# A change to a kernel

A Trainium2 kernel in raw Bass. Each change is traced through the code before it is run; then its result is given, and at the end why.

## The inputs

From the reference program:

~~~python
D_MODEL = 1024
BATCH = 1
SEQ = 1024
DEPTH = 1
DEC_BATCH = 8
DEC_SEQ = 8
PAST_LEN = 256
PAGE_SIZE = 128
N_META = 16
HEAD_DIM = 64
D_ATT = D_MODEL // 2
N_HEADS = D_ATT // HEAD_DIM
D_SSM = D_MODEL // 4
SSM_GROUP = 16
N_SSM_GROUPS = D_SSM // SSM_GROUP
SSM_STATE = 64
D_POOL = D_MODEL // 4
POOL_WINDOWS = (2, 4, 8, 16)
POOL_GROUP = D_POOL // len(POOL_WINDOWS)
POOL_BUF = max(POOL_WINDOWS) - 1
D_IN = 3 * D_ATT + N_HEADS + D_SSM + D_POOL
Q_BLOCK = 128
SCALE = HEAD_DIM ** -0.5
N_EXPERTS = 16
N_EXPERT_GROUPS = 4
EXPERTS_PER_GROUP = N_EXPERTS // N_EXPERT_GROUPS
TOP_K = 2
D_EXPERT = D_MODEL // 4
ALPHA = (2 * DEPTH) ** 0.25
BETA = (8 * DEPTH) ** -0.25
LN_EPS = 1e-5
NEG_INF = -1e30
DT_MIN = 1e-3
DT_MAX = 1e-1
kernel_name = 'hybrid_fox_s5_pool_moe_step'
~~~

The reference program's inputs, by name, type and shape:

~~~text
x_prompt: float32 [1, 1024, 1024]
x_sample: float32 [8, 8, 1024]
cache_k: float32 [20, 1, 128, 8, 64]
cache_v: float32 [20, 1, 128, 8, 64]
cache_logf: float32 [20, 1, 128, 8]
page_table: int32 [8, 2]
state_ssm_re: float32 [8, 1, 16, 64]
state_ssm_im: float32 [8, 1, 16, 64]
state_pool: float32 [8, 1, 15, 256]
meta_tokens: float32 [16, 1024]
ln0_g: float32 [1024]
ln0_b: float32 [1024]
w_in: float32 [1, 1024, 2056]
b_forget: float32 [1, 8]
ssm_lam_re: float32 [1, 16, 64]
ssm_lam_im: float32 [1, 16, 64]
ssm_log_dt: float32 [1, 16]
ssm_b_re: float32 [1, 16, 64, 16]
ssm_b_im: float32 [1, 16, 64, 16]
ssm_c_re: float32 [1, 16, 16, 64]
ssm_c_im: float32 [1, 16, 16, 64]
ssm_d: float32 [1, 256]
w_glu: float32 [1, 256, 256]
b_glu: float32 [1, 256]
w_pool: float32 [1, 4, 64, 64]
s_pool: float32 [1, 256]
w_out: float32 [1, 1024, 1024]
ln1_g: float32 [1, 1024]
ln1_b: float32 [1, 1024]
w_router: float32 [1024, 16]
b_router: float32 [16]
w_gate: float32 [1, 16, 1024, 256]
w_up: float32 [1, 16, 1024, 256]
w_down: float32 [1, 16, 256, 1024]
ln2_g: float32 [1, 1024]
ln2_b: float32 [1, 1024]
~~~

## The kernel

This version passes the check below. Parts that the changes do not touch are left out, as marked.

~~~python
import math
from contextlib import ExitStack, contextmanager
import concourse.bass as bass
from concourse import mybir
F32 = mybir.dt.float32
I32 = mybir.dt.int32
ALU = mybir.AluOpType
ACT = mybir.ActivationFunctionType
AX = mybir.AxisListType.X
P = 128
D = 1024
KD = D // P
SEQ, META = 1024, 16
NPR = META + SEQ
BS, TS = 8, 8
NSA = BS * TS
TOK = NPR + NSA
NT = (TOK + P - 1) // P
TP = NT * P
# ... lines 20 to 34 left out
E, EG, DE = 16, 4, 256
MAIN, REM = 128, 32
CAP = MAIN + REM
NOV = 2 * TOK // (CAP + 1)
ALPHA = 2 ** 0.25
EPS = 1e-5
# ... lines 41 to 47 left out
        self.eng, self.sem, self.n = eng, sem, 0
    def __call__(self, ins):
        self.n += 1
        ins.then_inc(self.sem, 1)
        self.eng.wait_ge(self.sem, self.n)
def bcast_rows(ap, n):
# ... lines 54 to 59 stand in the diff
TURN_HI = 6.28125
TURN_LO = 2 * math.pi - TURN_HI
PI_IN = 3.1415925
def hybrid_step(nc, A, O):
    ctx = ExitStack()
    with ctx:
        def sb(name, shape, dt=F32):
            return ctx.enter_context(nc.sbuf_tensor(name, shape, dt))
        made = []
        def sem(name):
            made.append(nc.alloc_semaphore(name=name))
            return made[-1]
        @contextmanager
        def phase():
            made.clear()
            with ExitStack() as mem:
                with nc.Block() as block:
                    yield mem, block
            nc.clear_and_free_semaphores(list(made))
            nc.all_engine_barrier()
        duo = [ctx.enter_context(nc.psum_tensor(f"banks{2 * i}_{2 * i + 1}", [P, 1024], F32)) for i in range(4)]
        bank = [duo[i // 2][:, 512 * (i % 2):512 * (i % 2) + 512] for i in range(8)]
        score_slot = duo[0:2]
# ... lines 83 to 89 stand in the diff
        cum = sb("cum", [H, TP])
        ncum = sb("ncum", [H, TP])
        qs_T = sb("qs_T", [P, H // 2, NSA])
        ks_T = sb("ks_T", [P, H // 2, NSA])
        ones_col = sb("ones_col", [P, 1])
# ... lines 95 to 101 stand in the diff
            n = math.prod(shape)
            return arena[:, at:at + n], at + n
        o = 0
        a_, o = carve(o, 2, TP)
# ... lines 106 to 126 left out
        vflat = v_tok[:, :, :].rearrange("p t n -> p (t n)")
# ... lines 128 to 143 left out
        with phase() as (mem, block):
            def tmp(name, shape):
                return mem.enter_context(nc.sbuf_tensor(name, shape, F32))
# ... lines 147 to 193 left out
            s_o1 = sem("m_out_logf_a")
# ... lines 195 to 201 left out
            UNITS = [("wu", w_u, 0), ("wu", w_u, 1), ("wp", w_p, 0), ("wp", w_p, 1)]
# ... lines 203 to 291 left out
            def _(pe):
# ... lines 293 to 303 left out
                def project(c, u):
                    key, w, m = UNITS[u]
# ... lines 306 to 382 left out
                def take(c, u):
                    n = 4 * c + u
                    act.wait_ge(s_mm, n + 1)
                    m, (c0, cn) = UNITS[u][2], CHUNKS[c]
                    src = bank[2 + n % 2]
                    if u < 2:
                        S.copy(uT[:, m, c0:c0 + cn], src[:, 0:cn]).then_inc(s_free, 1)
                        return
                    pn = min(cn, NPR - c0)
                    ins = S.copy(line[:, m, PBUF + c0:PBUF + c0 + pn], src[:, 0:pn])
                    if c0 + cn > NPR:
                        ins = S.copy(
                            line[:, m, PBUF + NPR:LINE].rearrange("p (b r) -> p b r", b=BS)[:, :, PBUF:PBUF + TS],
                            src[:, pn:pn + NSA].rearrange("p (b r) -> p b r", b=BS))
                    ins.then_inc(s_free, 1)
# ... lines 398 to 443 left out
                def gain(t):
                    s = t % XSL
                    dve.wait_ge(s_cen, t + 1)
                    V.tensor_tensor(xin[s], xin[s], gb[:, 0, :], ALU.mult).then_inc(s_gained, 1)
# ... lines 448 to 791 left out
        with phase() as (mem, block):
# ... lines 793 to 871 left out
            def _(act):
                act.wait_ge(s_ld["bg"], 16)
                n = 0
                for m in range(2):
                    for c0, cn in CHUNKS_T:
# ... lines 877 to 879 left out
                        nc.scalar.activation(gate[n % 2][:, 0:cn], bank[4 + n % 2][:, 0:cn], ACT.Sigmoid,
                                             bias=bg[:, m:m + 1]).then_inc(s_gs, 1)
# ... lines 882 to 884 left out
                for m in range(2):
                    for c0, cn in CHUNKS_T:
                        act.wait_ge(s_pm, n + 1)
                        nc.scalar.activation(mixT[:, 6 + m, c0:c0 + cn], bank[6 + n % 2][:, 0:cn], ACT.Copy,
                                             scale=spc[:, m:m + 1]).then_inc(s_pc, 1)
# ... lines 890 to 957 left out
        with phase() as (mem, block):
            def tmp(name, shape):
                return mem.enter_context(nc.sbuf_tensor(name, shape, F32))
# ... lines 961 to 1050 left out
            s_dg = sem("a_diagonals_ready")
# ... lines 1052 to 1061 left out
            s_fill = [sem(f"a_unused_rows_filled{n}") for n in range(2)]
# ... lines 1063 to 1086 left out
            def _(sp):
# ... lines 1088 to 1093 left out
                                 ).then_inc(s_nb[i % 2], 16)
                rows(0)
# ... lines 1096 to 1108 stand in the diff
                    k0 = turned[i - 1, NT - 1, 0] + 3 if i else 2
                    k1 = turned[i - 1, NT - 1, 1] + 1 if i else 1
                    sp.wait_ge(s_cp[0], k0)
                    sp.wait_ge(s_cp[1], k1)
                    sp.dma_start(kp[0:8 * P, cols].rearrange("(t p) n -> p t n", p=P), k_tok[:, 0:8, :]).then_inc(s_ko[0], 16)
                    sp.dma_start(kp[8 * P:NPR, cols], k_tok[0:META, 8, :]).then_inc(s_ko[1], 16)
                    sp.dma_start(ks[:, cols], k_tok[META:META + NSA, 8, :]).then_inc(s_ko[2], 16)
# ... lines 1116 to 1119 left out
                for n in range(2):
                    sp.wait_ge(s_fill[n], fills[n])
                sp.wait_ge(s_woa, 16)
            @block.tensor
            def _(pe):
# ... lines 1125 to 1138 left out
                def project(i, u):
                    key, w = (("k", wk_s), ("q", wq_s))[u // 3]
# ... lines 1141 to 1176 left out
                def weigh(i, t, bl, u):
# ... lines 1178 to 1183 left out
                    at = (t % 4) * P if t < NT - 1 else 0
# ... lines 1185 to 1245 left out
            def _(act):
                S = nc.scalar
                taken = [0]
                def exps(i, t, h):
# ... lines 1250 to 1254 left out
                    S.activation(row, row, ACT.Exp, bias=mx[0:q, 2 * t + h, len(parts(t)) - 1:len(parts(t))], scale=-1.0,
                                 accum_out=lsum[0:q, 2 * t + h:2 * t + h + 1]).then_inc(s_ex, 1)
# ... lines 1257 to 1410 left out
        wsel = sb("wsel", [P, NT, 2])
        slot_i = sb("slot_i", [P, NT, 2], I32)
# ... lines 1413 to 1415 left out
        ov_cur = sb("ov_cur", [P, 1])
        ov_idx = sb("ov_idx", [P, 2], I32)
        slotf = sb("slotf", [P, NT, 2])
        ov_of = sb("ov_of", [P, NT, 2])
        ov_t = sb("ov_t", [P, 2])
        dump = sb("dump", [P, 2])
        with phase() as (mem, block):
# ... lines 1423 to 1454 left out
            at = BS * 320
# ... lines 1456 to 1480 left out
            sel = small(NT * 2, E).rearrange("p (t c) e -> p t c e", c=2)
            scr = small(NT * 2, E).rearrange("p (t c) e -> p t c e", c=2)
# ... lines 1483 to 1496 left out
            gcol = mem.enter_context(nc.sbuf_tensor("gcol", [P, 2, KD], F32))
            gsum = mem.enter_context(nc.sbuf_tensor("gsum", [P, 2, E], F32))
            pick = mem.enter_context(nc.sbuf_tensor("pick", [P, E], F32))
            shift_l = mem.enter_context(nc.sbuf_tensor("shift_l", [P, NT, E], F32))
            ln = [mem.enter_context(nc.sbuf_tensor(f"ln1_st{s}", [P, 20], F32)) for s in range(3)]
            DW = KD * DE
# ... lines 1503 to 1527 stand in the diff
                return e + e // 4
            B_HT, B_LG, B_SC, B_K, B_PT, B_OUT = 2, 4, 5, (6, 7), 6, 7
            LO, RK, TOT = 128, 192, 320
# ... lines 1531 to 1576 left out
            s_sct = sem("t_rows_scattered")
            s_tb = sem("t_overflow_table")
            s_oi = sem("o_index_ready")
            s_oq = sem("o_index_chain")
            s_of = sem("o_output_taken")
            s_ox = sem("o_rows_turned")
            s_oc = sem("o_rows_copied")
# ... lines 1584 to 1588 left out
            s_oA = sem("o_output_low")
            s_oD = sem("o_output_high")
# ... lines 1591 to 1597 left out
            s_xg = [sem(f"e_rows_loaded{n}") for n in range(2)]
            s_xr = sem("e_rest_rows_loaded")
# ... lines 1600 to 1606 left out
            s_yA = sem("e_output_low")
            s_yD = sem("e_output_high")
# ... lines 1609 to 1627 stand in the diff
                with eng.Fori(0, 1) as any_:
                    with eng.If(any_ < n):
# ... lines 1630 to 1634 left out
            def _(sp):
                sp.dma_start(ptab[:, :], A["page_table"].rearrange("(a b) j -> a (b j)", a=1)).then_inc(s_tab, 16)
                sp.dma_start(w_oh[1], A["w_out"][0].rearrange("(k p) n -> p k n", p=P)[:, :, 512:D]).then_inc(s_wob, 16)
                def load_x(t):
                    sp.dma_start(h_all[:, t, :], x_park[t]).then_inc(s_x[t], 16)
# ... lines 1640 to 1674 left out
                def load_down(e):
                    if e >= 5:
                        sp.wait_ge(s_dn, out_no(4 * ((e - 5) // 4) + 3) + 2)
                    sp.dma_start(w_dn[e % 5].rearrange("p (j d) -> p j d", j=2), down_src[e]).then_inc(s_dw[e % 5], 16)
# ... lines 1679 to 1688 stand in the diff
                def store(e):
                    sp.wait_ge(s_yA, out_no(e) + 1)
                    sp.wait_ge(s_yD, out_no(e) + 1)
                    sp.dma_start(y_park[e * CAP:e * CAP + MAIN, :], ys[e % 2]).then_inc(s_yo[e % 2], 16)
                def store_rest(g):
                    sp.wait_ge(s_yA, out_no(4 * g + 3) + 2)
                    sp.wait_ge(s_yD, out_no(4 * g + 3) + 2)
                    for n in range(4):
                        at = (4 * g + n) * CAP + MAIN
                        sp.dma_start(y_park[at:at + REM, :], yr[REM * n:REM * (n + 1), :]).then_inc(s_yr, 16)
# ... lines 1699 to 1751 left out
                def body(i):
# ... lines 1753 to 1755 left out
                    sp.dma_start(w_dn[2], gate_src[bass.ds(e, 1), :, :].rearrange("a p n -> p (a n)")).then_inc(s_ow, 16)
                    sp.dma_start(w_dn[3], up_src[bass.ds(e, 1), :, :].rearrange("a p n -> p (a n)")).then_inc(s_ow, 16)
                    sp.dma_start(w_dn[4].rearrange("p (j d) -> p j d", j=2),
                                 down_src[bass.ds(e, 1), :, :, :].rearrange("a p j d -> p (a j) d")).then_inc(s_ow, 16)
                def done(n):
                    sp.wait_ge(s_od, n * NT + 1)
                    sp.sem_inc(s_hold, 1)
                overflow(sp, lambda: None, body, done)
# ... lines 1764 to 1770 stand in the diff
                        sp.dma_start(yp[t * P - META:(t + 1) * P - META, :], h_all[:, t, :]).then_inc(s_o[s], 16)
                    else:
                        sp.dma_start(yp[t * P - META:SEQ, :], h_all[0:META, t, :]).then_inc(s_o[s], 16)
                        sp.dma_start(O["y_sample"].rearrange("b t d -> (b t) d"),
                                     h_all[META:META + NSA, t, :]).then_inc(s_o[s], 16)
                for s in range(SLOTS):
                    sp.wait_ge(s_o[s], 16 * len(range(s, NT, SLOTS)) + (16 if s == (NT - 1) % SLOTS else 0))
            @block.tensor
            def _(pe):
# ... lines 1780 to 1853 left out
                def scores(d):
# ... lines 1855 to 1859 left out
                    for n in range(7):
                        for i in range(2):
                            b = 2 * d + i
                            rows, at = slice(64 * i, 64 * i + 64), (0, 64 * i)
# ... lines 1864 to 1892 left out
                def turn_outputs(d):
                    pe.wait_ge(s_wo, d + 1)
                    for a in range(4):
                        last = T.transpose(bank[B_PT][:, a * P:(a + 1) * P], wo_s[:, a * P:(a + 1) * P], ident[:, :])
                    last.then_inc(s_ot, 1)
                def waited():
                    pe.sem_inc(s_holdp, 1)
                def body(i):
                    pe.wait_ge(s_ow, i * 48 + 48)
# ... lines 1902 to 1907 stand in the diff
                                                   h_all[:, t, 4 * half + k::KD], ident[:, :])
                        last.then_inc(s_ox, 1)
                        pe.wait_ge(s_oc, n * 2 + 2)
                        waited()
# ... lines 1912 to 1919 left out
                        pe.wait_ge(s_oA, n + 1)
                        pe.wait_ge(s_oD, n + 1)
                        waited()
                        for half in range(2):
                            for j in range(2):
                                last = T.matmul(bank[6 + half], hid[5][:, j, 0:P],
                                                w_dn[4][:, j * D + 512 * half:j * D + 512 * half + 512],
                                                start=(j == 0), stop=(j == 1))
                        last.then_inc(s_od, 1)
                def turn_rows(no, src):
                    for half in range(2):
# ... lines 1931 to 1937 stand in the diff
                        for k in range(KD):
                            last = T.matmul(bank[2 * (e % 2) + which][:, CAP * j:CAP * (j + 1)],
                                            w_gu[e % 2][:, DW * which + k * DE + j * P:DW * which + k * DE + (j + 1) * P],
                                            xall[:, e % 5, k, :], start=(k == 0), stop=(k == KD - 1))
                    return last
                def down(e):
                    pe.wait_ge(s_hid, e + 1)
                    pe.wait_ge(s_dw[e % 5], 16 * (e // 5 + 1))
                    if e >= 1:
                        pe.wait_ge(s_yA, out_no(e))
                        pe.wait_ge(s_yD, out_no(e))
# ... lines 1949 to 2005 left out
                for e in range(E):
# ... lines 2007 to 2015 left out
                    if e % 4 == 3 and e + 1 < E:
                        g = e // 4 + 1
                        pe.wait_ge(s_xr, 64 * (g + 1))
                        turn_rows(5 * g, xr)
                    if e + 1 < E:
                        pe.wait_ge(s_xg[(e + 1) % 2], 16 * ((e + 1) // 2 + 1))
# ... lines 2022 to 2026 left out
                pe.wait_ge(s_yA, out_no(E - 1) + 2)
                pe.wait_ge(s_yD, out_no(E - 1) + 2)
# ... lines 2029 to 2031 left out
                def done(n):
                    pe.wait_ge(s_oA, n * NT + 1)
# ... lines 2034 to 2053 stand in the diff
                def centre(t):
                    s = t % 3
                    act.wait_ge(s_var, t + 1)
                    S.activation(ln[s][:, 15:16], ln[s][:, 14:15], ACT.Sqrt).then_inc(s_std, 1)
                    act.wait_ge(s_nb, t + 1)
                    act.wait_ge(s_ht, 2 * t + 2)
                    S.activation(h_all[:, t, :], h_all[:, t, :], ACT.Identity, bias=ln[s][:, 17:18],
                                 scale=ln[s][:, 16:17]).then_inc(s_cen, 1)
# ... lines 2062 to 2083 left out
                for t in range(NT):
# ... lines 2085 to 2101 left out
                    if dec and t % 2 == 0:
# ... lines 2103 to 2105 left out
                        S.activation(pr_, bank[B_SC][:, 0:NK], ACT.Exp, bias=st[:, 0:1],
                                     accum_out=st[:, 1:2]).then_inc(s_ex, 1)
# ... lines 2108 to 2116 left out
                def copy_rest(g):
                    for half in range(2):
                        act.wait_ge(s_xt, 2 * 5 * g + half + 1)
                        src = bank[4 + half].rearrange("p (k n) -> p k n", k=4)
                        for n in range(4):
# ... lines 2122 to 2130 stand in the diff
                    act.wait_ge(s_gt, e + 1)
                    if e >= 2:
                        act.wait_ge(s_hid, e - 1)
                    S.activation(sil[e % 2], bank[2 * (e % 2)][:, 0:2 * CAP], ACT.Silu).then_inc(s_si, 1)
                    if e >= 5 and e % 4 == 1:
# ... lines 2136 to 2142 stand in the diff
                        copy_rows(e + 1)
# ... lines 2144 to 2180 stand in the diff
                chain = Link(pool, s_pc)
                imp = dict(allow_small_or_imprecise_dtypes=True)
# ... lines 2183 to 2202 left out
                chain(G.iota(dump[:, :], [[1, 2]], base=E * CAP + 2 * TP, channel_multiplier=2, **imp))
                def scatter(b):
                    pool.wait_ge(s_sl, b + 1)
                    pool.wait_ge(s_h, BATCH[b][1])
                    for t in range(*BATCH[b]):
                        rows = min(P, TOK - t * P)
# ... lines 2209 to 2215 stand in the diff
                    G.tensor_tensor(h_all[:, t, :], h_all[:, t, :], gb[:, 1, :], ALU.add).then_inc(s_h, 1)
                    if t == 5:
                        scatter(0)
                    if t == 7:
# ... lines 2220 to 2225 stand in the diff
                        n = i * NT + t
                        pool.wait_ge(s_oA, n + 2)
                        pool.sem_inc(s_holdg, 1)
                        pool.wait_ge(s_oD, n + 2)
# ... lines 2230 to 2232 left out
                        for c in range(2):
                            G.indirect_dma_start(out=y_park,
                                                 out_offset=bass.IndirectOffsetOnAxis(ap=ov_idx[:, c:c + 1], axis=0),
                                                 in_=ys[0], in_offset=None).then_inc(s_oy, 16)
# ... lines 2237 to 2263 stand in the diff
                chain = Link(dve, s_v)
                def residual(t):
# ... lines 2266 to 2268 left out
                    V.scalar_tensor_tensor(h_all[:, t, :], h_all[:, t, :], ALPHA, duo[0][:, :], ALU.mult, ALU.add).then_inc(s_res, 1)
                def measure(t):
# ... lines 2271 to 2275 left out
                    V.tensor_scalar_add(ln[s][:, 14:15], ln[s][:, 13:14], EPS).then_inc(s_var, 1)
# ... lines 2277 to 2319 left out
                def tt(o_, a, b, op):
                    chain(V.tensor_tensor(o_, a, b, op))
                def inner(x, n):
                    return x.unsqueeze(len(x.shape)).to_broadcast(list(x.shape) + [n])
                def outer(x, n):
                    return x.unsqueeze(1).to_broadcast([P, n, x.shape[1]])
                def choose(b):
                    t0, t1 = BATCH[b]
                    n = t1 - t0
                    ts = slice(t0, t1)
# ... lines 2330 to 2360 left out
                    tt(both[:, ts, :], sel[:, ts, 0, :], sel[:, ts, 1, :], ALU.add)
                    V.tensor_tensor(both[:, ts, :], both[:, ts, :], inner(valid[:, ts], E), ALU.mult).then_inc(s_both, 1)
                    tt(scr[:, ts, :, :], sel[:, ts, :, :], aff[:, ts, :].unsqueeze(2).to_broadcast([P, n, 2, E]), ALU.mult)
                    chain(V.tensor_reduce(wsel[:, ts, :], scr[:, ts, :, :], AX, ALU.add))
# ... lines 2365 to 2370 stand in the diff
                    ts = slice(t0, t1)
                    dve.wait_ge(s_rk, b + 1)
                    for t in range(t0, t1):
                        at = TOT + (t - t0) * E
                        tt(prior[:, t + 1, :], prior[:, t, :], bank[B_LG][:, at:at + E], ALU.add)
# ... lines 2376 to 2384 left out
                    V.tensor_copy(slot_i[:, ts, :], slotf[:, ts, :]).then_inc(s_sl, 1)
# ... lines 2386 to 2453 left out
                gained(NT - 1)
                shift_logits(NT - 1)
# ... lines 2456 to 2470 stand in the diff
                    dve.wait_ge(s_up, e + 1)
                    V.tensor_tensor(hid[e % 6].rearrange("p j n -> p (j n)"), sil[e % 2],
                                    bank[2 * (e % 2) + 1][:, 0:2 * CAP], ALU.mult).then_inc(s_hid, 1)
# ... lines 2474 to 2532 stand in the diff
        "s_pool", "w_out", "ln1_g", "ln1_b", "w_router", "b_router", "w_gate", "w_up", "w_down", "ln2_g", "ln2_b"]
_OUTS = [("y_prompt", (1, SEQ, D)), ("y_sample", (BS, TS, D)),
# ... lines 2535 to 2548 left out
    for name, shape in _OUTS:
# ... lines 2550 to 2553 left out
~~~

## The check

Each version is built for the chip and then run in the instruction-level simulator with its race detector on. The run must end, and the outputs must be finite and agree with the reference within bounds. A version can fail by a data race, a semaphore race, a deadlock, NaN or inf, wrong values, a read of memory that it has not written, or a refusal by the build. The simulator fills memory that was never written with NaN and refuses most reads of bytes that still belong to an earlier tile. The race detector takes semaphore waits and drains, with what follows from them, as order. Queue order serves between TensorE's matmuls and transposes, except in the row-tile case below; on another engine it does not order a compute instruction's write after an earlier compute instruction's read, whatever the distance. It also counts as data races, when nothing orders them, two engines on one PSUM bank and 32-partition quadrant, reads included; two matmuls from different row tiles of one tiling mode into one bank and quadrant; and two Pool instructions in which different Q7 cores both read or both write the same 16 partitions, the cores being counted from each operand's start partition. A wait on an engine's compute instruction covers its earlier compute instructions. Most reads of SBUF or PSUM bytes last written under another tensor's name are refused, padding included.

## Change 1, to the kernel above

~~~diff
--- before.py
+++ after.py
@@ -54,6 +54,7 @@
     return ap.rearrange("(a w) -> a w", a=1).to_broadcast([n, ap.shape[0]])
 SSMN = 64
 AR = 21120
+HW = D + E
 (LRE, LIM, LDT, DT, LRDT, LRDT4, MAG, MAG4, COS0, SIN0, KT, KT2, ANG, ANG2, COS, SIN,
  T0, T1, NR, DEN, GR, GI) = range(22)
 ROUND = 1.5 * 2 ** 23
@@ -83,7 +84,8 @@
         ctx.enter_context(nc.allow_non_contiguous_dma(reason="small parameter vectors"))
         ident = sb("ident", [P, P])
         causal = sb("causal", [P, P])
-        xT = sb("xT", [P, KD, TP])
+        rowbuf = sb("rowbuf", [P, NT * HW])
+        xT = rowbuf[:, 0:KD * TP].rearrange("p (k t) -> p k t", k=KD)
         mixT = sb("mixT", [P, KD, TP])
         v_tok = sb("v_tok", [P, NT, DA])
         gb = sb("gb", [P, 2, D])
@@ -95,7 +97,7 @@
         arena = sb("arena", [P, AR])
         x_park = nc.dram_tensor("x_park", (NT, P, D), F32).ap()
         gate_sums = nc.dram_tensor("gate_sums", (2, H, TP), F32).ap()
-        x_slots = nc.dram_tensor("x_slots", (E * CAP + 2 * TP, D), F32).ap()
+        x_slots = nc.dram_tensor("x_slots", (E * CAP + 2 * TP, HW), F32).ap()
         y_park = nc.dram_tensor("y_park", (E * CAP + 2 * TP + 2 * P, D), F32).ap()
         LINE = PBUF + NPR + BS * (PBUF + TS)
         def carve(at, *shape, names=""):
@@ -1096,13 +1098,12 @@
                 rows(1)
                 wo = A["w_out"][0].rearrange("(k p) n -> p k n", p=P)
                 sp.dma_start(w_oh[0], wo[:, :, 0:512]).then_inc(s_woa, 16)
-                fill = xT[:, :, :].rearrange("p k t -> p (k t)")
                 for n, (dst, r0, span) in enumerate(((x_slots, 0, E * CAP // 2), (x_slots, E * CAP // 2, E * CAP // 2),
                                                      (y_park, E * CAP, TP), (y_park, E * CAP + TP, TP + 2 * P))):
                     for r in range(r0, r0 + span, 4 * P):
                         nr = min(4 * P, r0 + span - r)
                         sp.dma_start(dst[r:r + nr, :].rearrange("(p a) d -> p (a d)", p=P),
-                                     fill[:, 0:nr * D // P]).then_inc(s_fill[n % 2], 16)
+                                     rowbuf[:, 0:nr * dst.shape[1] // P]).then_inc(s_fill[n % 2], 16)
                         fills[n % 2] += 16
                 for i in range(4):
                     cols = slice(i * P, i * P + P)
@@ -1503,25 +1504,34 @@
             w_gu = [vflat[:, 0:2 * DW], arena[:, 0:2 * DW]]
             w_dn = [arena[:, 2 * DW + DW * n:2 * DW + DW * (n + 1)] for n in range(5)]
             at = 7 * DW
-            xg = [arena[:, at + D * n:at + D * (n + 1)] for n in range(2)]
-            xr = arena[:, at + 2 * D:at + 3 * D]
-            ys = [arena[:, at + D * (3 + n):at + D * (4 + n)] for n in range(2)]
-            yr = arena[:, at + 5 * D:at + 6 * D]
-            sil = [arena[:, at + 6 * D + 2 * CAP * n:at + 6 * D + 2 * CAP * (n + 1)] for n in range(2)]
-            assert at + 6 * D + 4 * CAP <= AR
+            xg = [arena[:, at + HW * n:at + HW * (n + 1)] for n in range(2)]
+            xr = arena[:, at + 2 * HW:at + 3 * HW]
+            at += 3 * HW
+            ys = [arena[:, at + D * n:at + D * (n + 1)] for n in range(2)]
+            yr = arena[:, at + 2 * D:at + 3 * D]
+            assert at + 3 * D <= AR
             mall = mixT[:, :, :].rearrange("p k t -> p (k t)")
             xall = mall[:, 0:5 * KD * CAP].rearrange("p (s k n) -> p s k n", s=5, k=KD)
             at = 5 * KD * CAP
             hid = [mall[:, at + 2 * CAP * n:at + 2 * CAP * (n + 1)].rearrange("p (j n) -> p j n", j=2) for n in range(6)]
+            at += 6 * 2 * CAP
+            sil = [mall[:, at + 2 * CAP * n:at + 2 * CAP * (n + 1)] for n in range(2)]
+            at += 4 * CAP
+            wcol, wrest = mall[:, at:at + E], mall[:, at + E:at + E + E // 4]
+            assert at + E + E // 4 <= KD * TP
+            ov_w2 = mem.enter_context(nc.sbuf_tensor("ov_w2", [P, 2], F32))
+            ov_w = mem.enter_context(nc.sbuf_tensor("ov_w", [P, 1], F32))
             gate_src = A["w_gate"][0].rearrange("e (p k) f -> e p (k f)", p=P)
             up_src = A["w_up"][0].rearrange("e (p k) f -> e p (k f)", p=P)
             down_src = A["w_down"][0].rearrange("e (j p) d -> e p j d", p=P)
-            h_all = xT[:, :, :].rearrange("p k t -> p (k t)").rearrange("p (t d) -> p t d", d=D)
+            h_row = rowbuf[:, :].rearrange("p (t d) -> p t d", d=HW)
+            h_all = h_row[:, :, 0:D]
+            gates_of = h_row[:, :, D:HW]
             SLOTS = 8
-            ya = [arena[:, D * s:D * (s + 1)] for s in range(SLOTS)]
-            yb = [arena[:, D * (SLOTS + s):D * (SLOTS + s + 1)] for s in range(SLOTS)]
-            dg = [[vflat[:, P * (2 * t + c):P * (2 * t + c + 1)] for c in range(2)] for t in range(NT)]
-            st2 = [mem.enter_context(nc.sbuf_tensor(f"ln2_st{s}", [P, 20], F32)) for s in range(SLOTS)]
+            junk = [[arena[:, D * (2 * t + n):D * (2 * t + n + 1)] for n in range(2)] for t in range(NT)]
+            TAKEN = ("rest0", 0, 1, "rest1", 2, 3, 4, "rest2", 5, 6, 7, 8, "rest3", 9, 10, 11, 12, 13, 14, 15)
+            taken_no = {w: n + 1 for n, w in enumerate(TAKEN)}
+            st2 = [mem.enter_context(nc.sbuf_tensor(f"ln2_st{s}", [P, 8], F32)) for s in range(SLOTS)]
             def turn_no(e):
                 return e + e // 4 + 1
             def out_no(e):
@@ -1609,19 +1619,23 @@
             s_yo = [sem(f"e_output_stored{n}") for n in range(2)]
             s_yr = sem("e_rest_stored")
             s_g2 = [sem(f"f_gain_shift{n}") for n in range(2)]
-            s_ya = [sem(f"f_first_rows{s}") for s in range(SLOTS)]
-            s_yb = [sem(f"f_second_rows{s}") for s in range(SLOTS)]
-            s_dg = sem("f_weights_on_diagonals")
-            s_w1 = sem("f_rows_weighted")
-            s_sum = sem("f_summed")
-            s_v2 = sem("f_vector_chain")
+            s_wc = sem("e_row_weights_taken")
+            s_al = sem("e_stream_scaled")
+            s_ya = [sem(f"f_first_rows_added{t}") for t in range(NT)]
+            s_yb = [sem(f"f_second_rows_added{t}") for t in range(NT)]
+            s_p1 = sem("f_row_sums")
+            s_nm = sem("f_negated_means")
+            s_p2 = sem("f_square_sums")
             s_var2 = sem("f_variance")
             s_std2 = sem("f_std")
-            s_nb2 = sem("f_bias")
-            s_cen2 = sem("f_centred")
-            s_gn2 = sem("f_gained")
-            s_y = sem("f_output_ready")
+            s_v2 = sem("f_vector_chain")
+            s_o1 = sem("f_centred_and_gained")
+            s_rs = sem("f_inverse_std")
+            s_yv = sem("f_ready_by_vector")
+            s_yp = sem("f_ready_by_pool")
             s_o = [sem(f"f_output_stored{s}") for s in range(SLOTS)]
+            LATE = (5, 7)
+            EARLY = tuple(t for t in range(NT) if t not in LATE)
             def overflow(eng, prologue, body, epilogue):
                 n = eng.value_load(ov_n[0:1, 0:1], min_val=0, max_val=NOV)
                 prologue()
@@ -1679,10 +1693,12 @@
                 def load_rows(e):
                     if e >= 2:
                         sp.wait_ge(s_xt, 2 * turn_no(e - 2) + 2)
+                        sp.wait_ge(s_wc, taken_no[e - 2])
                     sp.dma_start(xg[e % 2], x_slots[e * CAP:e * CAP + MAIN, :]).then_inc(s_xg[e % 2], 16)
                 def load_rest(g):
                     if g >= 1:
                         sp.wait_ge(s_xt, 2 * (5 * (g - 1)) + 2)
+                        sp.wait_ge(s_wc, taken_no[f"rest{g - 1}"])
                     for n in range(4):
                         at = (4 * g + n) * CAP + MAIN
                         sp.dma_start(xr[REM * n:REM * (n + 1), :], x_slots[at:at + REM, :]).then_inc(s_xr, 16)
@@ -1764,7 +1780,10 @@
                 yp = O["y_prompt"][0]
                 for t in range(NT):
                     s = t % SLOTS
-                    sp.wait_ge(s_y, t + 1)
+                    if t in LATE:
+                        sp.wait_ge(s_yp, LATE.index(t) + 1)
+                    else:
+                        sp.wait_ge(s_yv, EARLY.index(t) + 1)
                     if t == 0:
                         sp.dma_start(yp[0:P - META, :], h_all[META:P, t, :]).then_inc(s_o[s], 16)
                     elif t < NT - 1:
@@ -1902,6 +1921,8 @@
                     waited()
                     for t in range(NT):
                         n = i * NT + t
+                        pe.wait_ge(s_al, NT)
+                        waited()
                         for half in range(2):
                             for k in range(4):
                                 last = T.transpose(bank[4 + half][:, k * P:(k + 1) * P],
@@ -1931,7 +1952,7 @@
                         if no >= 1:
                             pe.wait_ge(s_xc, 2 * no - 1 + half)
                         for k in range(4):
-                            last = T.transpose(bank[4 + half][:, k * P:(k + 1) * P], src[:, 4 * half + k::KD], ident[:, :])
+                            last = T.transpose(bank[4 + half][:, k * P:(k + 1) * P], src[:, 4 * half + k:D:KD], ident[:, :])
                         last.then_inc(s_xt, 1)
                 def gate_or_up(e, which):
                     for j in range(2):
@@ -2034,20 +2055,6 @@
                     pe.wait_ge(s_oD, n * NT + 1)
                     waited()
                 overflow(pe, released, body, done)
-                for t in range(NT):
-                    s, b = t % SLOTS, t % 4
-                    rows = slice(0, min(P, TOK - t * P))
-                    pe.wait_ge(s_dg, 2 * t + 2)
-                    pe.wait_ge(s_ya[s], 16 * (t // SLOTS + 1))
-                    pe.wait_ge(s_yb[s], 16 * (t // SLOTS + 1))
-                    if t >= 4:
-                        pe.wait_ge(s_sum, t - 3)
-                    for half in range(2):
-                        cols = slice(512 * half, 512 * half + 512)
-                        for c, y in enumerate((ya, yb)):
-                            last = T.matmul(duo[b][rows, cols], dg[t][c][rows, rows], y[s][rows, cols],
-                                            start=(c == 0), stop=(c == 1))
-                    last.then_inc(s_w1, 1)
             @block.scalar
             def _(act):
                 S = nc.scalar
@@ -2122,9 +2129,10 @@
                             last = S.copy(xall[:, (4 * g + n) % 5, 4 * half:4 * half + 4, MAIN:CAP],
                                           src[:, :, REM * n:REM * (n + 1)])
                         last.then_inc(s_xc, 1)
-                def low(no, dst):
+                def low(no, dst, weight, key):
                     act.wait_ge(s_dn, no + 1)
-                    S.copy(dst[:, 0:512], bank[6]).then_inc(s_yA, 1)
+                    act.wait_ge(s_wc, taken_no[key])
+                    S.activation(dst[:, 0:512], bank[6], ACT.Copy, scale=weight).then_inc(s_yA, 1)
                 copy_rest(0)
                 copy_rows(0)
                 for e in range(E):
@@ -2136,7 +2144,7 @@
                         g = (e - 5) // 4
                         if g >= 1:
                             act.wait_ge(s_yr, 64 * g)
-                        low(out_no(4 * g + 3) + 1, yr)
+                        low(out_no(4 * g + 3) + 1, yr, wrest[:, g:g + 1], f"rest{g}")
                     if e % 4 == 3 and e + 1 < E:
                         copy_rest(e // 4 + 1)
                     if e + 1 < E:
@@ -2144,37 +2152,47 @@
                     if e >= 1:
                         if e >= 3:
                             act.wait_ge(s_yo[(e - 1) % 2], 16 * ((e - 1) // 2))
-                        low(out_no(e - 1), ys[(e - 1) % 2])
+                        low(out_no(e - 1), ys[(e - 1) % 2], wcol[:, e - 1:e], e - 1)
                 act.wait_ge(s_yo[(E - 1) % 2], 16 * ((E - 1) // 2))
-                low(out_no(E - 1), ys[(E - 1) % 2])
+                low(out_no(E - 1), ys[(E - 1) % 2], wcol[:, E - 1:E], E - 1)
                 act.wait_ge(s_yr, 64 * (E // 4 - 1))
-                low(out_no(E - 1) + 1, yr)
+                low(out_no(E - 1) + 1, yr, wrest[:, E // 4 - 1:E // 4], "rest3")
                 def body(i):
                     for t in range(NT):
                         n = i * NT + t
                         act.wait_ge(s_ox, n + 1)
                         for half in range(2):
-                            S.copy(xall[:, 4, 4 * half:4 * half + 4, 0:P],
-                                   bank[4 + half].rearrange("p (k n) -> p k n", k=4)).then_inc(s_oc, 1)
+                            S.activation(xall[:, 4, 4 * half:4 * half + 4, 0:P],
+                                         bank[4 + half].rearrange("p (k n) -> p k n", k=4), ACT.Copy,
+                                         scale=1.0 / ALPHA).then_inc(s_oc, 1)
                         act.wait_ge(s_ogu, n + 1)
                         S.activation(sil[1][:, 0:2 * P], bank[0][:, 0:2 * P], ACT.Silu).then_inc(s_os, 1)
                         act.wait_ge(s_od, n + 2)
                         act.wait_ge(s_of, n + 1)
-                        S.copy(ys[0][:, 0:512], bank[6]).then_inc(s_oA, 1)
+                        S.activation(ys[0][:, 0:512], bank[6], ACT.Copy, scale=ov_w[:, 0:1]).then_inc(s_oA, 1)
                 act.wait_ge(s_tb, 1)
                 act.wait_ge(s_yo[0], 16 * E // 2)
                 overflow(act, lambda: act.sem_inc(s_oA, 1), body, lambda n: act.wait_ge(s_of, n * NT + 1))
-                for t in range(NT):
-                    for c in range(2):
-                        S.activation(dg[t][c], ident[:, :], ACT.Copy, scale=wsel[:, t, c:c + 1]).then_inc(s_dg, 1)
-                for u in range(NT):
-                    s = u % SLOTS
-                    rows = slice(0, min(P, TOK - u * P))
-                    act.wait_ge(s_var2, u + 1)
-                    S.activation(st2[s][rows, 15:16], st2[s][rows, 14:15], ACT.Sqrt).then_inc(s_std2, 1)
-                    act.wait_ge(s_nb2, u + 1)
-                    S.activation(h_all[rows, u, :], h_all[rows, u, :], ACT.Identity, bias=st2[s][rows, 17:18],
-                                 scale=st2[s][rows, 16:17]).then_inc(s_cen2, 1)
+                def sums(t):
+                    rows = slice(0, min(P, TOK - t * P))
+                    act.wait_ge(s_yb[t], 16)
+                    S.activation(junk[t][0][rows, :], h_all[rows, t, :], ACT.Copy,
+                                 accum_out=st2[t % SLOTS][rows, 0:1]).then_inc(s_p1, 1)
+                def squares(t):
+                    rows = slice(0, min(P, TOK - t * P))
+                    act.wait_ge(s_nm, t + 1)
+                    S.activation(junk[t][1][rows, :], h_all[rows, t, :], ACT.Square, bias=st2[t % SLOTS][rows, 1:2],
+                                 accum_out=st2[t % SLOTS][rows, 2:3]).then_inc(s_p2, 1)
+                def deviation2(t):
+                    rows = slice(0, min(P, TOK - t * P))
+                    act.wait_ge(s_var2, t + 1)
+                    S.activation(st2[t % SLOTS][rows, 4:5], st2[t % SLOTS][rows, 3:4], ACT.Sqrt).then_inc(s_std2, 1)
+                for t in range(NT + 1):
+                    if t < NT:
+                        sums(t)
+                    if t >= 1:
+                        squares(t - 1)
+                        deviation2(t - 1)
             @block.gpsimd
             def _(pool):
                 G = nc.gpsimd
@@ -2209,7 +2227,7 @@
                         for c in range(2):
                             G.indirect_dma_start(
                                 out=x_slots, out_offset=bass.IndirectOffsetOnAxis(ap=slot_i[0:rows, t, c:c + 1], axis=0),
-                                in_=h_all[0:rows, t, :], in_offset=None).then_inc(s_sct, 16)
+                                in_=h_row[0:rows, t, :], in_offset=None).then_inc(s_sct, 16)
                 pool.wait_ge(s_gb[1], 16)
                 for t in range(NT):
                     pool.wait_ge(s_gn, t + 1)
@@ -2220,6 +2238,21 @@
                         scatter(1)
                 scatter(2)
                 scatter(3)
+                pool.wait_ge(s_sct, 16 * 2 * NT)
+                for n, w in enumerate(TAKEN):
+                    if isinstance(w, int):
+                        pool.wait_ge(s_xg[w % 2], 16 * (w // 2 + 1))
+                        G.tensor_copy(wcol[:, w:w + 1], xg[w % 2][:, D + w:D + w + 1]).then_inc(s_wc, 1)
+                    else:
+                        g = int(w[4:])
+                        pool.wait_ge(s_xr, 64 * (g + 1))
+                        for r in range(4):
+                            last = G.tensor_copy(wrest[REM * r:REM * (r + 1), g:g + 1],
+                                                 xr[REM * r:REM * (r + 1), D + 4 * g + r:D + 4 * g + r + 1])
+                        last.then_inc(s_wc, 1)
+                    if n >= len(TAKEN) - NT:
+                        t = n - (len(TAKEN) - NT)
+                        G.tensor_scalar(h_all[:, t, :], h_all[:, t, :], ALPHA, None, ALU.mult).then_inc(s_al, 1)
                 pool.wait_ge(s_tb, 1)
                 def body(i):
                     for t in range(NT):
@@ -2237,27 +2270,28 @@
                         pool.wait_ge(s_oy, n * 32 + 32)
                         pool.sem_inc(s_of, 1)
                 overflow(pool, lambda: pool.sem_inc(s_of, 1), body, lambda n: None)
-                def gather(t):
-                    s = t % SLOTS
+                def gather(t, c):
                     rows = min(P, TOK - t * P)
-                    if t >= SLOTS:
-                        pool.wait_ge(s_w1, t - SLOTS + 1)
-                    for c, (dst, sm_) in enumerate(((ya, s_ya), (yb, s_yb))):
-                        G.indirect_dma_start(out=dst[s][0:rows, :], out_offset=None, in_=y_park,
-                                             in_offset=bass.IndirectOffsetOnAxis(ap=slot_i[0:rows, t, c:c + 1], axis=0)
-                                             ).then_inc(sm_[s], 16)
+                    if c == 1:
+                        pool.wait_ge(s_ya[t], 16)
+                    G.indirect_dma_start(out=h_all[0:rows, t, :], out_offset=None, in_=y_park,
+                                         in_offset=bass.IndirectOffsetOnAxis(ap=slot_i[0:rows, t, c:c + 1], axis=0),
+                                         compute_op=ALU.add).then_inc((s_ya, s_yb)[c][t], 16)
                 for n in range(2):
                     pool.wait_ge(s_yo[n], 16 * E // 2)
                 pool.wait_ge(s_yr, 64 * E // 4)
-                for t in range(SLOTS):
-                    gather(t)
+                pool.wait_ge(s_al, NT)
+                for t in range(NT + 3):
+                    if t < NT:
+                        gather(t, 0)
+                    if t >= 3:
+                        gather(t - 3, 1)
                 pool.wait_ge(s_g2[1], 16)
-                for t in range(NT):
-                    rows = min(P, TOK - t * P)
-                    pool.wait_ge(s_gn2, t + 1)
-                    G.tensor_tensor(h_all[0:rows, t, :], h_all[0:rows, t, :], gb[0:rows, 1, :], ALU.add).then_inc(s_y, 1)
-                    if t + SLOTS < NT:
-                        gather(t + SLOTS)
+                for t in LATE:
+                    pool.wait_ge(s_o1, t + 1)
+                    pool.wait_ge(s_rs, t + 1)
+                    G.scalar_tensor_tensor(h_all[:, t, :], h_all[:, t, :], st2[t % SLOTS][:, 5:6], gb[:, 1, :],
+                                           ALU.mult, ALU.add).then_inc(s_yp, 1)
             @block.vector
             def _(dve):
                 V = nc.vector
@@ -2365,6 +2399,8 @@
                     tt(wsum[:, ts], wsel[:, ts, 0], wsel[:, ts, 1], ALU.add)
                     chain(V.reciprocal(wsum[:, ts], wsum[:, ts]))
                     tt(wsel[:, ts, :], wsel[:, ts, :], inner(wsum[:, ts], 2), ALU.mult)
+                    tt(scr[:, ts, :, :], sel[:, ts, :, :], inner(wsel[:, ts, :], E), ALU.mult)
+                    tt(gates_of[:, ts, :], scr[:, ts, 0, :], scr[:, ts, 1, :], ALU.add)
                 def slots(b):
                     t0, t1 = BATCH[b]
                     n = t1 - t0
@@ -2456,15 +2492,16 @@
                 choose(3)
                 slots(3)
                 overflow_table()
-                def high(no, dst):
+                def high(no, dst, weight, key):
                     dve.wait_ge(s_dn, no + 1)
-                    V.tensor_copy(dst[:, 512:D], bank[7]).then_inc(s_yD, 1)
+                    dve.wait_ge(s_wc, taken_no[key])
+                    V.tensor_scalar(dst[:, 512:D], bank[7], weight, None, ALU.mult).then_inc(s_yD, 1)
                 for e in range(E):
                     if e >= 5 and e % 4 == 1:
                         g = (e - 5) // 4
                         if g >= 1:
                             dve.wait_ge(s_yr, 64 * g)
-                        high(out_no(4 * g + 3) + 1, yr)
+                        high(out_no(4 * g + 3) + 1, yr, wrest[:, g:g + 1], f"rest{g}")
                     if e >= 6:
                         dve.wait_ge(s_dn, out_no(4 * ((e - 6) // 4) + 3) + 2)
                     dve.wait_ge(s_si, e + 1)
@@ -2474,59 +2511,67 @@
                     if e >= 1:
                         if e >= 3:
                             dve.wait_ge(s_yo[(e - 1) % 2], 16 * ((e - 1) // 2))
-                        high(out_no(e - 1), ys[(e - 1) % 2])
+                        high(out_no(e - 1), ys[(e - 1) % 2], wcol[:, e - 1:e], e - 1)
                 dve.wait_ge(s_yo[(E - 1) % 2], 16 * ((E - 1) // 2))
-                high(out_no(E - 1), ys[(E - 1) % 2])
+                high(out_no(E - 1), ys[(E - 1) % 2], wcol[:, E - 1:E], E - 1)
                 dve.wait_ge(s_yr, 64 * (E // 4 - 1))
-                high(out_no(E - 1) + 1, yr)
+                high(out_no(E - 1) + 1, yr, wrest[:, E // 4 - 1:E // 4], "rest3")
                 def body(i):
                     for t in range(NT):
                         n = i * NT + t
                         V.tensor_copy(ov_cur[:, :], ov_e[:, bass.ds(i, 1)]).then_inc(s_oq, 1)
-                        dve.wait_ge(s_oq, n * 5 + 1)
+                        dve.wait_ge(s_oq, n * 7 + 1)
                         V.tensor_tensor(ov_t[:, :], slotf[:, t, :], dump[:, :], ALU.subtract).then_inc(s_oq, 1)
-                        dve.wait_ge(s_oq, n * 5 + 2)
+                        dve.wait_ge(s_oq, n * 7 + 2)
                         V.scalar_tensor_tensor(ov_t[:, :], ov_of[:, t, :], ov_cur[:, 0:1], ov_t[:, :],
                                                ALU.is_equal, ALU.mult).then_inc(s_oq, 1)
-                        dve.wait_ge(s_oq, n * 5 + 3)
+                        dve.wait_ge(s_oq, n * 7 + 3)
                         V.tensor_tensor(ov_t[:, :], ov_t[:, :], dump[:, :], ALU.add).then_inc(s_oq, 1)
-                        dve.wait_ge(s_oq, n * 5 + 4)
+                        dve.wait_ge(s_oq, n * 7 + 4)
                         dve.wait_ge(s_of, n + 1)
+                        V.scalar_tensor_tensor(ov_w2[:, :], ov_of[:, t, :], ov_cur[:, 0:1], wsel[:, t, :],
+                                               ALU.is_equal, ALU.mult).then_inc(s_oq, 1)
+                        dve.wait_ge(s_oq, n * 7 + 5)
+                        V.tensor_reduce(ov_w[:, 0:1], ov_w2[:, :], AX, ALU.add).then_inc(s_oq, 1)
+                        dve.wait_ge(s_oq, n * 7 + 6)
                         V.tensor_copy(ov_idx[:, :], ov_t[:, :]).then_inc(s_oi, 1)
                         dve.wait_ge(s_oi, n + 1)
                         dve.wait_ge(s_os, n + 1)
                         V.tensor_tensor(hid[5][:, :, 0:P], sil[1][:, 0:2 * P].rearrange("p (j n) -> p j n", j=2),
                                         bank[1][:, 0:2 * P].rearrange("p (j n) -> p j n", j=2), ALU.mult).then_inc(s_oh, 1)
                         dve.wait_ge(s_od, n + 2)
-                        V.tensor_copy(ys[0][:, 512:D], bank[7]).then_inc(s_oD, 1)
+                        V.tensor_scalar(ys[0][:, 512:D], bank[7], ov_w[:, 0:1], None, ALU.mult).then_inc(s_oD, 1)
                         dve.sem_inc(s_oq, 1)
                 dve.wait_ge(s_tb, 1)
                 dve.wait_ge(s_yo[0], 16 * E // 2)
                 overflow(dve, lambda: dve.sem_inc(s_oD, 1), body, lambda n: dve.wait_ge(s_of, n * NT + 1))
                 chain2 = Link(dve, s_v2)
-                def gain(t):
+                def negated_mean(t):
                     rows = slice(0, min(P, TOK - t * P))
-                    dve.wait_ge(s_cen2, t + 1)
-                    V.tensor_tensor(h_all[rows, t, :], h_all[rows, t, :], gb[rows, 0, :], ALU.mult).then_inc(s_gn2, 1)
-                dve.wait_ge(s_g2[0], 16)
-                for t in range(NT):
+                    dve.wait_ge(s_p1, t + 1)
+                    V.tensor_scalar(st2[t % SLOTS][rows, 1:2], st2[t % SLOTS][rows, 0:1], -1.0 / D, None,
+                                    ALU.mult).then_inc(s_nm, 1)
+                def finish(t):
                     s = t % SLOTS
                     rows = slice(0, min(P, TOK - t * P))
-                    dve.wait_ge(s_w1, t + 1)
-                    V.scalar_tensor_tensor(h_all[rows, t, :], h_all[rows, t, :], ALPHA, duo[t % 4][rows, :],
-                                           ALU.mult, ALU.add).then_inc(s_sum, 1)
-                    dve.wait_ge(s_sum, t + 1)
-                    V.bn_stats(st2[s][rows, 0:6], h_all[rows, t, 0:512])
-                    chain2(V.bn_stats(st2[s][rows, 6:12], h_all[rows, t, 512:1024]))
-                    chain2(V.bn_aggr(st2[s][rows, 12:14], st2[s][rows, 0:12]))
-                    V.tensor_scalar_add(st2[s][rows, 14:15], st2[s][rows, 13:14], EPS).then_inc(s_var2, 1)
-                    if t:
-                        gain(t - 1)
+                    dve.wait_ge(s_p2, t + 1)
+                    V.tensor_scalar(st2[s][rows, 3:4], st2[s][rows, 2:3], 1.0 / D, EPS, ALU.mult, ALU.add).then_inc(s_var2, 1)
+                    V.scalar_tensor_tensor(h_all[rows, t, :], h_all[rows, t, :], st2[s][rows, 1:2], gb[rows, 0, :],
+                                           ALU.add, ALU.mult).then_inc(s_o1, 1)
                     dve.wait_ge(s_std2, t + 1)
-                    chain2(V.reciprocal(st2[s][rows, 16:17], st2[s][rows, 15:16]))
-                    V.tensor_scalar(st2[s][rows, 17:18], st2[s][rows, 12:13], st2[s][rows, 16:17], -1.0,
-                                    ALU.mult, ALU.mult).then_inc(s_nb2, 1)
-                gain(NT - 1)
+                    V.reciprocal(st2[s][rows, 5:6], st2[s][rows, 4:5]).then_inc(s_rs, 1)
+                    if t not in LATE:
+                        dve.wait_ge(s_o1, t + 1)
+                        dve.wait_ge(s_rs, t + 1)
+                        V.scalar_tensor_tensor(h_all[rows, t, :], h_all[rows, t, :], st2[s][rows, 5:6], gb[rows, 1, :],
+                                               ALU.mult, ALU.add).then_inc(s_yv, 1)
+                dve.wait_ge(s_g2[0], 16)
+                dve.wait_ge(s_g2[1], 16)
+                for t in range(NT + 1):
+                    if t < NT:
+                        negated_mean(t)
+                    if t >= 1:
+                        finish(t - 1)
 _INS = ["x_prompt", "x_sample", "cache_k", "cache_v", "cache_logf", "page_table", "state_ssm_re", "state_ssm_im",
         "state_pool", "meta_tokens", "ln0_g", "ln0_b", "w_in", "b_forget", "ssm_lam_re", "ssm_lam_im",
         "ssm_log_dt", "ssm_b_re", "ssm_b_im", "ssm_c_re", "ssm_c_im", "ssm_d", "w_glu", "b_glu", "w_pool",
~~~

### Trace

1. Hunks in order.
 - Constants: `HW = D + E` = 1040.
 - `rowbuf` [128, 9360] replaces `xT`, which becomes a view of columns 0:9216; `x_slots` rows widen to HW.
 - The fill reads `rowbuf` with `dst.shape[1]`.
 - Layout: `xg`, `xr` are HW wide; `sil`, `wcol`, `wrest` move into `mall`; `h_row`, `h_all`, `gates_of`, `junk`, `TAKEN`, `st2` [P, 8].
 - Semaphores: `s_wc`, `s_al`, per-tile `s_ya`/`s_yb`, the f_ set.
 - SP: row loads wait on `s_wc`; output stores wait on `s_yv` or `s_yp`.
 - PE: `s_al` wait in the overflow body, slice end `D`, final matmuls removed.
 - ACT: `low` scales; sums, squares and deviation are new.
 - Pool: scatter of `h_row`, the `TAKEN` loop, accumulating gathers, LATE tiles.
 - DVE: gates, `high`, overflow weights, `finish`.

2. Space. TOK = 1040+64 = 1104, NT = 9, TP = 1152. Arena: 7*2048 = 14336, plus 3*1040 = 17456, plus 3072 = 20528, below 21120. `mall`: 6400+1920+640+20 = 8980, below 9216. `rowbuf` grows by 144 floats, 576 bytes, while `st2` shrinks. The SBUF total cannot be formed from the printed lines; the growth is small.

3. Does the fill read unwritten bytes? 512 rows give 512*1040/128 = 4160 columns against 4096 before. Both end inside k = 3 (3456..4607), at token columns 640 and 704, within TOK. The new columns are tokens that `xT` holds, under the same tensor. `x_slots` halves are 1280 rows: 512, 512, 256. Closed; unused slots hold finite gate columns.

4. Are the 16 gate columns written before a scatter reads them? `tt(gates_of[:, ts, :], ...)` is chained in `choose(b)`; `slots(b)` later increments `s_sl`, and `scatter(b)` has `pool.wait_ge(s_sl, b + 1)`. Shapes are [P, n, 2, 16] for `scr` and [P, n, 16] for the gates. Closed.

5. Does scaling `h_all` by ALPHA meet a reader? `pool.wait_ge(s_sct, 16 * 2 * NT)` waits for all 18 scatters. PE's logit transposes precede `centre` by `s_ht`. The overflow body waits `s_al` for NT, and ACT undoes the factor with `scale=1.0 / ALPHA`. The gathers also wait `s_al`. Closed.

6. Row loads and `s_wc`. `TAKEN` has 20 entries: rest0=1, 0=2, 1=3, rest1=4, 2=5, up to 15=20. `load_rows(2)` waits 2, `load_rows(4)` waits 5, `load_rows(15)` waits `taken_no[13]` = 18. Number 5 needs rest1 loaded, and `load_rest(1)` asks only for `s_xt` >= 2 and `s_wc` >= 1. The order of SP's calls is left out, so no cycle is shown.

7. The Pool copies. Each rest entry issues four: `G.tensor_copy(wrest[REM * r:REM * (r + 1), g:g + 1], xr[REM * r:...])`, with start partitions 0, 32, 64, 96. Question: which cores do them? The check counts cores from each operand's start. So r=1 has cores 0 and 1 on partitions 32-63, r=2 the same cores on 64-95, r=3 on 96-127. Among the four, partitions are disjoint.

8. The neighbour is `G.tensor_copy(wcol[:, w:w + 1], xg[w % 2][:, ...])`, starting at partition 0 over 128 partitions, in which core 2 serves 32-47 and core 3 serves 48-63. After rest0 comes entry 0. Partitions 32-47 are read and written by core 0 in the r=1 copy and by core 2 in the `wcol` copy. Does a wait lie between them? Only `pool.wait_ge(s_xg[0], 16)`. `load_rows(0)` skips its `if e >= 2` waits, so that DMA follows nothing the rest0 copy did. The Pool never waits on `s_wc`, the semaphore that the last rest copy increments.

9. Middle and last trips. Entry 1 then rest1: the wait is `s_xr` >= 128, whose load waited `s_wc` >= 1, which covers rest0 but not the `wcol` copies of entries 0 and 1. Before rest3, n=11 also issues a 128-partition `tensor_scalar` on tile 0, and nothing waits for it before the r=1 copy. After rest3 (n=12) a full `tensor_scalar` for t=1 follows directly with no wait. The Trainium skill's GPSIMD page states that consecutive Pool instructions are no barrier between the Q7 cores. The bytes differ (`wrest`/`wcol`, `xr`/`xg`), but the check's rule names the 16 partitions, and two reads count as well as two writes. Under that wording the pairs race on every schedule.

10. Scaled evacuations: ACT and DVE wait `s_wc` at `taken_no[key]` before reading the weight, and the last rest copy's completion covers its three predecessors. PSUM input with an SBUF [P, 1] scalar is legal on both. Closed.

11. Overflow chain: the DVE makes six instruction increments of `s_oq` plus one `sem_inc`, seven per trip, matching `n * 7`. `ov_w` is rewritten after `s_of` reaches n+1, hence after the previous ACT read. Closed.

12. Gathers: `gather(t, 1)` waits `s_ya[t]`, so the two accumulates into one tile are ordered, as the skill's DMA page requires. Issue from GpSimd suits an accumulate. `y_park` stores are waited through `s_yo` and `s_yr`. `sums(t)` waits `s_yb[t]`. `junk[8][1]` ends at 18432 and overlaps `ys[0]`, whose stores the Pool awaited before the gathers. Closed.

13. `st2` slot 0 is reused by t=8. `negated_mean(8)` rewrites column 1; its readers at t=0 are covered by `s_p2` and `s_o1`. `reciprocal` for t=8 rewrites column 5; the t=0 reader precedes the `s_o1` instruction of t=1, which the DVE waits for. LATE tiles 5 and 7 have slots nobody reuses. SP's counts for EARLY (0,1,2,3,4,6,8) match the DVE's order. Closed.

14. Forecast: values, counts and the other orders hold on the printed lines. The fault met first is step 8: partition-offset Pool copies beside full-width Pool instructions, with different cores on the same 16 partitions and no wait between. The remaining doubt is whether the detector also asks for shared bytes. A data race is forecast.

Verdict before the run: it fails with a data race (chance of passing: 30 in 100).

### Result

The version was refused by the build.

~~~text
ValueError: I-9136: Engine Pool is invalid for TensorScalarPtr instruction. Must be DVE. A scalar_tensor_tensor runs only on the Vector engine (DVE), and the compiler refuses the program. Use nc.vector.scalar_tensor_tensor
  line 2596, in kernel: hybrid_step(nc, ins, outs)
  line 2196, in hybrid_step: @block.gpsimd
  line 2293, in _: G.scalar_tensor_tensor(h_all[:, t, :], h_all[:, t, :], st2[t % SLOTS][:, 5:6], gb[:, 1, :],
~~~

## Why change 1 failed

Another version passed the same check. Against the failing version (the hunks that bear on the fault; 4 others are left out):

~~~diff
--- before.py
+++ after.py
@@ -1631,11 +1633,8 @@
             s_v2 = sem("f_vector_chain")
             s_o1 = sem("f_centred_and_gained")
             s_rs = sem("f_inverse_std")
-            s_yv = sem("f_ready_by_vector")
-            s_yp = sem("f_ready_by_pool")
+            s_yv = sem("f_output_ready")
             s_o = [sem(f"f_output_stored{s}") for s in range(SLOTS)]
-            LATE = (5, 7)
-            EARLY = tuple(t for t in range(NT) if t not in LATE)
             def overflow(eng, prologue, body, epilogue):
                 n = eng.value_load(ov_n[0:1, 0:1], min_val=0, max_val=NOV)
                 prologue()
@@ -1780,10 +1779,7 @@
                 yp = O["y_prompt"][0]
                 for t in range(NT):
                     s = t % SLOTS
-                    if t in LATE:
-                        sp.wait_ge(s_yp, LATE.index(t) + 1)
-                    else:
-                        sp.wait_ge(s_yv, EARLY.index(t) + 1)
+                    sp.wait_ge(s_yv, t + 1)
                     if t == 0:
                         sp.dma_start(yp[0:P - META, :], h_all[META:P, t, :]).then_inc(s_o[s], 16)
                     elif t < NT - 1:
@@ -2286,12 +2270,6 @@
                         gather(t, 0)
                     if t >= 3:
                         gather(t - 3, 1)
-                pool.wait_ge(s_g2[1], 16)
-                for t in LATE:
-                    pool.wait_ge(s_o1, t + 1)
-                    pool.wait_ge(s_rs, t + 1)
-                    G.scalar_tensor_tensor(h_all[:, t, :], h_all[:, t, :], st2[t % SLOTS][:, 5:6], gb[:, 1, :],
-                                           ALU.mult, ALU.add).then_inc(s_yp, 1)
             @block.vector
             def _(dve):
                 V = nc.vector
@@ -2560,11 +2555,10 @@
                                            ALU.add, ALU.mult).then_inc(s_o1, 1)
                     dve.wait_ge(s_std2, t + 1)
                     V.reciprocal(st2[s][rows, 5:6], st2[s][rows, 4:5]).then_inc(s_rs, 1)
-                    if t not in LATE:
-                        dve.wait_ge(s_o1, t + 1)
-                        dve.wait_ge(s_rs, t + 1)
-                        V.scalar_tensor_tensor(h_all[rows, t, :], h_all[rows, t, :], st2[s][rows, 5:6], gb[rows, 1, :],
-                                               ALU.mult, ALU.add).then_inc(s_yv, 1)
+                    dve.wait_ge(s_o1, t + 1)
+                    dve.wait_ge(s_rs, t + 1)
+                    V.scalar_tensor_tensor(h_all[rows, t, :], h_all[rows, t, :], st2[s][rows, 5:6], gb[rows, 1, :],
+                                           ALU.mult, ALU.add).then_inc(s_yv, 1)
                 dve.wait_ge(s_g2[0], 16)
                 dve.wait_ge(s_g2[1], 16)
                 for t in range(NT + 1):
~~~

The rule comes from the message: "A scalar_tensor_tensor runs only on the Vector engine (DVE)".

The change ends the Pool block with `for t in LATE:`, where `LATE = (5, 7)`. For both tiles it issues `G.scalar_tensor_tensor(h_all[:, t, :], h_all[:, t, :], st2[t % SLOTS][:, 5:6], gb[:, 1, :], ALU.mult, ALU.add)`. The [P, 1] scalar `st2[t % SLOTS][:, 5:6]` goes with a second tensor `gb[:, 1, :]`. The message calls this a TensorScalarPtr instruction, for which Pool is invalid. No wait, count or address enters into it: the traceback points at this call under `@block.gpsimd`, and no program results.

The repair deletes the Pool loop. In `finish`, the test `if t not in LATE:` goes, so `V.scalar_tensor_tensor` finishes all nine tiles after waits on `s_o1` and `s_rs`. `s_yp`, `LATE` and `EARLY` vanish, and SP waits `sp.wait_ge(s_yv, t + 1)` for every tile. This cures the fault: the same operation runs on an engine that takes it. The parent kernel's final Pool step was `G.tensor_tensor(..., ALU.add)`, a plain two-tensor add, which was accepted.

The trace in hindsight. Step 13 met the LATE tiles and checked only slot reuse and SP's counts. Step 10 checked operand legality for ACT and DVE alone. No step asked whether Pool accepts `G.scalar_tensor_tensor`, and step 14 passed over it. The printed code gave a warning without proof: every other printed `scalar_tensor_tensor` is issued by `V`, and the old Pool tail was a `tensor_tensor`. The rule itself belongs to the builder.

Steps 7 to 9 name a second hazard. The `wrest` copies start at partitions 0, 32, 64 and 96, beside full-width `wcol` copies. In the r=1 copy core 0 serves partitions 32-47, in the `wcol` copy core 2 does, and the only printed wait between them, `pool.wait_ge(s_xg[w % 2], ...)`, does not order them. That reading fits the check's rule but was not run, because the build stops earlier; "on every schedule" therefore stands untested. Whether the passing version keeps those copies cannot be read here, because four of its hunks are left out. The ranking in step 14 was wrong because a build refusal comes before any race.

To carry over. When a change moves an elementwise step to another engine, check first whether that engine accepts the operation itself; here a `scalar_tensor_tensor` on Pool was refused before any ordering question could arise.
